# A change to a kernel

A Trainium2 kernel in Tile for eight cores. Each change is traced through the code before it is run; then its result is given, and at the end why.

## The inputs

From the reference program:

~~~python
D_MODEL = 1024
BATCH = 1
SEQ = 1024
DEPTH = 2
N_A_LAYERS = DEPTH // 2
N_B_LAYERS = DEPTH - N_A_LAYERS
RET_HEADS = 4
RET_QK_DIM = D_MODEL // RET_HEADS
RET_V_DIM = 2 * D_MODEL // RET_HEADS
RET_CHUNK = 128
ROPE_BASE = 10000.0
SWA_HEADS = 16
SWA_KV_HEADS = 4
SWA_GROUP = SWA_HEADS // SWA_KV_HEADS
SWA_HEAD_DIM = 64
WINDOW = 128
BLOCK = WINDOW
REL_BUCKETS = 32
REL_MAX_DIST = 128
D_FF = 2816
CONV_WIDTH = 3
NORM_EPS = 1e-6
kernel_name = "yoco_retention_swa_sink_hybrid"
_drawn_inputs = setup_float32
def setup_float32(seed: int = 0) -> dict:
    key = jax.random.key(0)
    ks = jax.random.split(key, 24)
    D, F = D_MODEL, D_FF
    nrm = lambda k, shape, s: jax.random.normal(k, shape, jnp.float32) * s
    ret_in_cols = 2 * RET_HEADS * RET_QK_DIM + 2 * RET_HEADS * RET_V_DIM
    return {
        "x": nrm(ks[0], (BATCH, SEQ, D), 1.0),
        "c": nrm(ks[1], (BATCH, D), 1.0),
        "norm_g": 1.0 + nrm(ks[2], (DEPTH, 4, D), 0.05),
        "ada_w": nrm(ks[3], (DEPTH, D, 6 * D), 0.1 * D ** -0.5),
        "ada_b": nrm(ks[4], (DEPTH, 6 * D), 0.01),
        "ret_w_in": nrm(ks[5], (N_A_LAYERS, D, ret_in_cols), D ** -0.5),
        "ret_w_out": nrm(ks[6], (N_A_LAYERS, RET_HEADS * RET_V_DIM, D), (RET_HEADS * RET_V_DIM) ** -0.5),
        "kv_norm_g": 1.0 + nrm(ks[7], (D,), 0.05),
        "kv_ada_w": nrm(ks[8], (D, 2 * D), 0.1 * D ** -0.5),
        "kv_ada_b": nrm(ks[9], (2 * D,), 0.01),
        "kv_w": nrm(ks[10], (D, 2 * SWA_KV_HEADS * SWA_HEAD_DIM), D ** -0.5),
        "swa_w_q": nrm(ks[11], (N_B_LAYERS, D, SWA_HEADS * SWA_HEAD_DIM), D ** -0.5),
        "swa_w_o": nrm(ks[12], (N_B_LAYERS, SWA_HEADS * SWA_HEAD_DIM, D), (SWA_HEADS * SWA_HEAD_DIM) ** -0.5),
        "swa_sinks": nrm(ks[13], (N_B_LAYERS, SWA_HEADS), 0.5),
        "rel_bias": nrm(ks[14], (REL_BUCKETS, SWA_HEADS), 0.5),
        "ffn_w_up": nrm(ks[15], (DEPTH, D, 2 * F), D ** -0.5),
        "ffn_conv_w": nrm(ks[16], (DEPTH, CONV_WIDTH, 2 * F), CONV_WIDTH ** -0.5),
        "ffn_conv_b": nrm(ks[17], (DEPTH, 2 * F), 0.01),
        "ffn_w_down": nrm(ks[18], (DEPTH, F, D), F ** -0.5),
    }
def setup_float32(seed=0):
    import zlib
    import numpy as np
    out = dict(_drawn_inputs(seed))
    spreads = {}
    factors = {'swa_sinks': 8.0, 'ffn_conv_b': 4.106}
    for name, (base, spread) in spreads.items():
        noise = np.random.default_rng([zlib.crc32(name.encode()), seed]).standard_normal(out[name].shape)
        drawn = base * np.exp(spread * noise) if base else spread * noise
        out[name] = __import__('jax').numpy.asarray(drawn.astype(out[name].dtype))
    for name, factor in factors.items():
        out[name] = (out[name] * factor).astype(out[name].dtype)
    return out
def setup_inputs():
    return {k: jnp.asarray(v).astype(jnp.bfloat16) for k, v in setup_float32(0).items()}
~~~

## The kernel

This version passes the check below. Parts that the changes do not touch are left out, as marked.

~~~python
import heapq
import math
import einops
import numpy as np
import ml_dtypes
from concourse import mybir, bass
from concourse.libnrt import PhysicalAddress, logical_to_physical_core_id
from concourse.kernels.custom_comms.operand import DstId, remote_transfer
BF = mybir.dt.bfloat16
F32 = mybir.dt.float32
I32 = mybir.dt.int32
AF = mybir.ActivationFunctionType
OP = mybir.AluOpType
# ... lines 14 to 52 left out
            oh[32, j] = -1e30
    return oh.astype(NB)
def _peers(arm):
    me = arm.logical % 8
    base = arm.logical - me
    ph = [PhysicalAddress.from_phys(logical_to_physical_core_id(base + r, arm.node_id_4, trn_type="TRN2")) for r in range(8)]
    return me, [DstId(rid=p.rid, pnc=p.pnc) for p in ph]
_BONUS = {'f00': 3.8, 'f10': 5.0, 'gg0': 87.2, 'n00': 55.4, 'n10': -55.4, 'n20': -149.8, 'out0': -23.7, 'p00': -50.9, 'p10': 117.9, 'p20': 99.3, 'p30': 79.4, 'qk0': 53.7, 'ra0': 1.3, 'ro0': -2.8, 'sw0': 14.5, 'vv0': 4.6, 'p01': 23.7, 'ra1': 40.5, 'n01': 19.0, 'mods2': -14.3, 'out1': -71.2, 'vv1': 68.2, 'prep': 37.0, 'p11': 97.8, 'sw1': -17.7, 'p21': 47.7, 'n11': 46.3, 'ro1': 51.8, 'p31': -54.7, 'f11': -0.0, 'gg1': -11.3, 'qk1': 0.2, 'n21': 123.8, 'f01': -0.9}
class _View:
    def __init__(self, t, chain, p0, pn, idx, dt):
        self.t, self.chain, self.p0, self.pn, self.idx, self.dt = t, chain, p0, pn, idx, dt
        self._m = None
    def __getitem__(self, s):
        if not isinstance(s, tuple):
            s = (s,)
        p = s[0]
        a, b, _ = p.indices(self.pn)
        return _View(self.t, self.chain + [("get", s)], self.p0 + a, b - a, self.idx[s[1:]] if len(s) > 1 else self.idx, self.dt)
    def rearrange(self, pat, **kw):
        l, r = pat.split("->")
        q = l.strip().split(" ", 1)[1] + " -> " + r.strip().split(" ", 1)[1]
        return _View(self.t, self.chain + [("rearrange", pat, kw)], self.p0, self.pn, einops.rearrange(self.idx, q, **kw), self.dt)
    def unsqueeze(self, d):
        return _View(self.t, self.chain + [("unsqueeze", d)], self.p0, self.pn, np.expand_dims(self.idx, d - 1), self.dt)
    def broadcast_to(self, shape):
        return _View(self.t, self.chain + [("broadcast_to", shape)], self.p0, self.pn, np.broadcast_to(self.idx, shape[1:]), self.dt)
# ... lines 79 to 89 left out
    def real(self):
        a = self.t.real()[:]
        for c in self.chain:
            if c[0] == "get":
                a = a[c[1]]
            elif c[0] == "rearrange":
                a = a.rearrange(c[1], **c[2])
            elif c[0] == "unsqueeze":
                a = a.unsqueeze(c[1])
            elif c[0] == "broadcast_to":
                a = a.broadcast_to(c[1])
            else:
                a = a.bitcast(c[1])
        return a
_SEQ = {}
_FREE_ORDER = ("pT", "sb", "dg", "s", "kr")
class _Tile:
    def __init__(self, pool, shape, dt, name, tag, bufs, psum):
        self.pool, self.shape, self.dt, self.name, self.tag, self.bufs, self.psum = pool, shape, dt, name, tag, bufs, psum
        seqs = _SEQ.setdefault(id(pool), {})
        self.fsize = int(np.prod(shape[1:]))
        self._idx = np.arange(self.fsize).reshape(shape[1:])
        self.key = (id(pool), tag)
        self._r = None
        self.acc = []
        self.left = 0
        self.held = False
        self.lastpe = None
        self.seq = seqs.setdefault(tag, [0, 0])
        self.num = self.seq[0]
        self.seq[0] += 1
    def real(self):
        if self._r is None:
            self._r = self.pool.tile(list(self.shape), self.dt, name=self.name, tag=self.tag, bufs=self.bufs)
        return self._r
    def __getitem__(self, s):
        v = _View(self, [], 0, self.shape[0], self._idx, self.dt)
        if s == slice(None):
# ... lines 128 to 142 stand in the diff
        deps = set(after)
        tiles = set()
        for write, vs in ((False, ins), (True, outs)):
            for v in vs:
                t, m = v.t, v.mask()
                tiles.add(t)
                for (j, w, p0, pn, m2) in t.acc:
                    if j != i and (w or write) and p0 < v.p0 + v.pn and v.p0 < p0 + pn and j not in deps and (m & m2).any():
                        deps.add(j)
        for write, vs in ((False, ins), (True, outs)):
            for v in vs:
                v.t.acc.append((i, write, v.p0, v.pn, v.mask()))
        if eng == "PE":
            for v in outs:
                if v.t.lastpe is not None:
                    deps.add(v.t.lastpe)
                v.t.lastpe = i
        o.deps, o.succ, o.tiles = deps, [], tiles
        self.ops.append(o)
        return i
    def schedule(self):
        ops = self.ops
# ... lines 165 to 170 left out
        for i in range(len(ops) - 1, -1, -1):
            o = ops[i]
            o.prio = o.dur + o.lat + o.occ + max((ops[s].prio + (0.15 if ops[s].eng != o.eng else 0.06) for s in o.succ), default=0.0)
        for o in ops:
            o.prio += self.bonus.get(o.stage, 0.0)
        ready = {}
        engt = {}
# ... lines 178 to 184 stand in the diff
        order = []
        now = 0.0
        left = len(ops)
        heapq.heappush(events, (0.0, -1, -1))
        for o in ops:
            engt.setdefault(o.eng, 0.0)
        while left or events:
# ... lines 192 to 201 left out
            while events and events[0][0] <= now + 1e-9:
                _, k2, i2 = heapq.heappop(events)
                todo.append((k2, i2))
            for kind, i in todo:
                if kind == 1:
                    for t in ops[i].tiles:
                        t.left -= 1
# ... lines 209 to 215 stand in the diff
                best = None
                for i in ready[e]:
                    o = ops[i]
                    if best is not None and o.prio <= ops[best].prio:
                        continue
                    need = {}
                    for t in o.tiles:
                        if not t.held:
                            need[t.key] = need.get(t.key, 0) + 1
                            if slots.get(t.key, 0) + need[t.key] > t.bufs or (not t.psum and t.tag not in _FREE_ORDER and t.num > t.seq[1] + need[t.key] - 1):
                                break
                    else:
                        best = i
# ... lines 229 to 235 stand in the diff
                        t.seq[1] += 1
                        slots[t.key] = slots.get(t.key, 0) + 1
                o.start, o.end = now, now + o.dur
                engt[e] = o.end
                if o.occ:
                    d0 = max(o.end + 0.5, dma[0])
# ... lines 242 to 247 stand in the diff
                for s in o.succ:
                    q = ops[s]
                    r = o.end if e == "PE" == q.eng else o.end + o.lat + (0.15 if q.eng != e else (0.12 if e == "DVE" else 0.06))
                    q.ready = max(q.ready, r)
                    q.npred -= 1
                    if q.npred == 0:
                        heapq.heappush(events, (q.ready, 2, s))
        return order
# ... lines 256 to 261 stand in the diff
    def __getattr__(self, meth):
        eng = getattr(self.eng, meth)
        def call(*args, **kw):
            first = list(args)
            isv = lambda a: isinstance(a, _View)
            outs = [kw[k] for k in ("out", "accum_out") if isv(kw.get(k))]
            ins = [v for k, v in kw.items() if k not in ("out", "accum_out") and isv(v)]
# ... lines 269 to 273 left out
            nm = self.name
            if nm == "PE":
                mov = kw["rhs"] if "rhs" in kw else args[1]
                dur = max(mov.n if "rhs" in kw else mov.pn, 50) / 1950.0 + 0.003
            elif nm == "ACT":
                ap = sum(0.093 for k in ("scale", "bias") if isv(kw.get(k)))
                dur = (0.055 if args_psum(kw) else 0.094) + n * 0.000833 + ap
            elif nm == "POOL":
                dur = 0.1 + n * 0.00125
            else:
# ... lines 284 to 291 left out
                dur = 0.075 + n * rate / 1000 + (0.06 if any(isv(kw.get(k)) for k in ("scalar", "scalar1")) else 0)
            lat = 0.0
            if nm == "PE":
                lat = 0.06
            elif nm == "ACT":
                lat = 0.05
            def emit():
                eng(*[a.real() if isv(a) else a for a in args], **{k: (v.real() if isv(v) else v) for k, v in kw.items()})
            return self.rec.add(nm, emit, ins, outs, dur, lat, meth)
        return call
def kernel(tc, ins, outs):
    from contextlib import ExitStack
    nc = tc.nc
    out = outs[0]
    pid = nc.sync.partition_id()
    ph_ = pid // 2
    pe_ = pid % 2
# ... lines 309 to 314 stand in the diff
        def tile(self, shape, dt, name, tag=None, bufs=1):
            self.n += 1
            return _Tile(self.pool, shape, dt, name, tag or f"{name}", bufs, self.psum)
    with ExitStack() as es:
        K = Pool(es.enter_context(tc.sbuf_pool(name="k", bufs=1)))
        PS = Pool(es.enter_context(tc.psum_pool(name="ps", bufs=1)), True)
        DR = es.enter_context(tc.tile_pool(name="dr", bufs=1, space=bass.MemoryType.DRAM))
        def r2(shape, dt, name, tag=None, bufs=2):
            return K.tile(shape, dt, name, tag or name, bufs)
        def mmt():
            return PS.tile([128, 512], F32, "mm", "mm", 5)
        def mit(shape, dt=F32):
            return PS.tile(shape, dt, "mi", "mi", 2)
        def load(dst, src, nbytes=None):
# ... lines 329 to 338 left out
            return ap.rearrange("(k p) n -> p k n", p=128)
        def rows(ap):
            return ap.rearrange("(j p) -> j p", p=128)
        agb = [[K.tile([128, 8, 256], BF, f"agb{c}{f}") for f in range(2)] for c in range(2)]
# ... lines 343 to 352 stand in the diff
        ada_w = ins["ada_w"]
        wm1 = K.tile([128, 8, 256], BF, "wm1", "w4")
        load(wm1[:], kp(ada_w[0, :, bass.ds(pid * 256, 256)]))
        xr = K.tile([128, 1024], BF, "xr", "xrkT")
        for c in range(2):
            load(xr[64 * c:64 * c + 64, :], ins["x"][0, bass.ds(pid * 64 + 512 * c, 64), :])
# ... lines 359 to 361 left out
        ri = ins["ret_w_in"]
        wret = K.tile([128, 10240], BF, "wret")
        w_qk, w_v, w_g = (wret[:, 2048 * i:2048 * i + 2048].rearrange("p (k n) -> p k n", k=8) for i in range(3))
        w_ro = wret[:, 6144:8192].rearrange("p (k n) -> p k n", k=2)
        rot = wret[:, 8192:10240].rearrange("p (k n) -> p k n", k=2)
        load(w_qk, kp(ri[0, :, bass.ds(pe_ * 1024 + ph_ * 256, 256)]))
        load(w_v, kp(ri[0, :, bass.ds(pid * 256 + 2048, 256)]))
# ... lines 369 to 374 stand in the diff
        P.memset(onef[:], 1.0)
        cc_box = []
        def send(dst, src, nbytes, **kw):
            def emit():
                s = next(cc_box[1])
                d = dst.real()
                inc = cc_box[0].remote_dma_broadcast_einops(d, src.real(), remote_sem=s, **kw)
                cc_box[0].wait_inc(s, inc, acquire=[d])
# ... lines 383 to 389 left out
        def pair(dsts, src, lat):
            def emit():
                s = next(cc_box[1])
                cc = cc_box[0]
                for arm in tc.SwitchCoreId([mybir.EngineType.Pool], n=128):
                    me, ph = _peers(arm)
                    cc.remote_dma_fused([
                        remote_transfer(dst_ids=[ph[me ^ 1]], dma_engine_mask=0xff00, remote_sem=s.sem, src=src.real(), dst=dsts[me % 2].real()),
                        remote_transfer(dst_ids=[ph[me]], dma_engine_mask=0x00ff, remote_sem=s.sem, src=src.real(), dst=dsts[me % 2].real())])
                cc.wait_inc(s, 16, acquire=[d.real() for d in dsts])
            rec.add("POOL", emit, [src], list(dsts), 0.4, 0.4, "pair", occ=lat)
# ... lines 401 to 415 left out
        A.activation(out=ec[:], in_=pc[:], func=AF.Exp, scale=-1.0)
        V.tensor_scalar(out=ec[:], in0=ec[:], scalar1=1.0, scalar2=None, op0=OP.add)
        V.reciprocal(out=ec[:], in_=ec[:])
        V.tensor_tensor(out=sc[:], in0=pc[:], in1=ec[:], op=OP.mult)
# ... lines 420 to 428 left out
        V.tensor_copy(out=ms1[:], in_=pm[:])
        send(md1[:], ms1[:], 1024, repeat="R p f -> S p R f")
        xT = []
        for c in range(2):
            px = mit([128, 8, 64], BF)
            for k in range(8):
                T.transpose(px[:, k, :], xr[64 * c:64 * c + 64, k * 128:(k + 1) * 128], ident[64 * c:64 * c + 64, 64 * c:64 * c + 64])
            t = K.tile([128, 8, 64], BF, f"xT{c}")
            V.tensor_copy(out=t[:], in_=px[:])
            xT.append(t)
        vb = K.tile([128, 112], F32, "vb")
        pv = mit([128, 112], BF)
# ... lines 441 to 460 stand in the diff
                fs = slice(4 * f, 4 * f + 4)
                h = r2([128, 4, 64], BF, f"h{f}")
                if a is None:
                    V.tensor_tensor(out=h[:], in0=xT[c][:, fs, :], in1=bck(rs, 4), op=OP.mult)
                else:
                    xa = r2([128, 4, 64], BF, f"xa{f}")
                    V.tensor_tensor(out=xa[:], in0=xT[c][:, fs, :], in1=a[:, fs, :], op=OP.mult)
                    V.tensor_tensor(out=xa[:], in0=xa[:], in1=bck(rs, 4), op=OP.mult)
                    V.tensor_tensor(out=h[:], in0=xa[:], in1=sh[:, fs, :], op=OP.add)
                hsrc.append(h[:])
                allgather(agb[c][f], h[:].rearrange("p k r -> p (k r)"))
# ... lines 472 to 484 stand in the diff
            load(dst, src)
        wm2 = K.tile([128, 12288], BF, "wm2", "wbig")
        wm2v = wm2[:].rearrange("p (k n) -> p k n", k=8)
        def late_loads(stage, g):
            if stage == 0:
# ... lines 490 to 532 left out
        def load_ffn(l, src=None):
# ... lines 534 to 563 left out
        def mods2():
# ... lines 565 to 585 left out
            gv = lambda l, i: vb[:, 48 + (l * 4 + i) * 8:48 + (l * 4 + i) * 8 + 8]
# ... lines 587 to 604 left out
        vr, sg, oT = {}, {}, {}
        Rps = PS.tile([128, 2, 256], F32, "Rps")
        def ret_qk(c):
            e = []
            for t in range(2):
                ps = mmt()
# ... lines 611 to 617 stand in the diff
            t1 = r2([128, 512], BF, "rt1", bufs=1)
            t2 = r2([128, 512], BF, "rt2", bufs=1)
            V.tensor_tensor(out=q[:, 0, :], in0=e[0][:], in1=co, op=OP.mult)
            V.tensor_tensor(out=t2[:], in0=e[0][:], in1=si, op=OP.mult)
            V.tensor_tensor(out=t1[:], in0=e[1][:], in1=si, op=OP.mult)
            V.tensor_tensor(out=q[:, 1, :], in0=e[1][:], in1=co, op=OP.mult)
# ... lines 624 to 628 left out
        def ret_vg(c):
            v = r2([128, 4, 256], BF, "vrow")
            pt = mit([128, 4, 256], BF)
            for t in range(2):
                ps = mmt()
# ... lines 634 to 643 stand in the diff
        def ret_g(c):
            s = r2([128, 2, 512], BF, "sg")
            for t in range(2):
                ps = mmt()
                for k in range(8):
# ... lines 649 to 655 stand in the diff
            sg[c] = s
            if c == 0:
                late_loads(3, s[0:1, 0, 0:1])
# ... lines 659 to 667 stand in the diff
                ps = mmt()
                for t in range(2):
                    T.matmul(ps[:, 0:128], lhsT=kk[:, t, bs], rhs=q[:, t, bs], start=(t == 0), stop=(t == 1))
# ... lines 671 to 742 stand in the diff
                    T.matmul(ps[:], lhsT=w_ro[:, t, k * 128:(k + 1) * 128], rhs=o[:, t, :], start=(t == 0), stop=(t == 1))
                evac_y(c, ps, k)
        def post(c, gg):
            sqs, yg = [], []
            y = r2([128, 8, 64], BF, "yy")
            for f in range(2):
                fs = slice(4 * f, 4 * f + 4)
                t4 = r2([128, 4, 256], BF, f"t4{f}", bufs=1)
                yf = y[:, fs, :].rearrange("p k r -> p (k r)")
                V.tensor_tensor(out=t4[:], in0=a2b[c][f][:, 0:4, :], in1=a2b[c][f][:, 4:8, :], op=OP.add)
# ... lines 753 to 759 stand in the diff
            rs = rms(sqs)
            for f in range(2):
                fs = slice(4 * f, 4 * f + 4)
                V.tensor_tensor(out=g[:, fs, :], in0=g[:, fs, :], in1=bck(rs, 4), op=OP.mult)
                V.tensor_tensor(out=xT[c][:, fs, :], in0=xT[c][:, fs, :], in1=g[:, fs, :], op=OP.add)
        def ffn(l, c, halo):
            act = []
            for t in range(3):
                n = 128 if t < 2 else 96
                uc = []
                for g in range(2):
# ... lines 771 to 781 left out
                    A.activation(out=x[0:n, :], in_=ps[0:n, :], func=AF.Identity, scale=w[2], bias=w[3])
                    V.scalar_tensor_tensor(out=x[0:n, :], in0=u[0:n, 0:512], scalar=w[0], in1=x[0:n, :], op0=OP.mult, op1=OP.add)
                    V.scalar_tensor_tensor(out=x[0:n, :], in0=u[0:n, 1:513], scalar=w[1], in1=x[0:n, :], op0=OP.mult, op1=OP.add)
                    uc.append(x)
                a = r2([128, 512], BF, f"fa{t}")
                e = r2([128, 512], F32, "eb", bufs=1)
# ... lines 788 to 794 stand in the diff
                ps = mmt()
                for t, (a, n) in enumerate(act):
                    T.matmul(ps[:], lhsT=w_dn[l][0:n, t, k * 128:(k + 1) * 128], rhs=a[0:n, :], start=(t == 0), stop=(t == 2))
# ... lines 798 to 800 left out
        kqb = K.tile([128, 2], F32, "kqb")
        kT = K.tile([128, 1152], BF, "kT", "xrkT")
        qT = K.tile([128, 1024], BF, "qT")
        vv = K.tile([128, 8, 64], BF, "vv")
        def swa_prep():
# ... lines 806 to 808 left out
            bs = K.tile([128, 2, 384], BF, "bs")
# ... lines 810 to 816 left out
            def st(h):
# ... lines 818 to 831 left out
            pb = mit([128, 2])
# ... lines 833 to 837 left out
            V.tensor_scalar(out=kqb[:, 1:2], in0=pb[:, 1:2], scalar1=0.125, scalar2=None, op0=OP.mult)
            for k in range(8):
                V.tensor_scalar(out=w_kq[:, k, 0:128], in0=w_kq[:, k, 0:128], scalar1=M["akv"][:, k:k + 1], scalar2=None, op0=OP.mult)
                V.tensor_scalar(out=w_kq[:, k, 128:256], in0=w_kq[:, k, 128:256], scalar1=M["aq"][:, k:k + 1], scalar2=None, op0=OP.mult)
        def swa(c):
            ps = mmt()
# ... lines 844 to 857 stand in the diff
            A.activation(out=qT[:, 512 * c:512 * c + 512], in_=ps[:], func=AF.Identity, bias=kqb[:, 1:2], scale=0.125)
            ops = mmt()
            for bp in range(2):
# ... lines 861 to 864 left out
                pp = K.tile([128, 2, 2, 256], BF, "pp", "pp", 2)
                for h in range(2):
                    ps = mmt()
                    pv = ps[:].rearrange("p (b j) -> p b j", b=2)
                    for b in range(2):
                        gb = 4 * c + 2 * bp + b
# ... lines 871 to 884 left out
                for b in range(2):
                    gb = 4 * c + 2 * bp + b
                    h0 = 1 if gb == 0 else 0
                    pt = mit([128, 2, 2, 128], BF)
                    for h in range(2):
                        V.tensor_scalar(out=pp[:, b, h, 128 * h0:256], in0=pp[:, b, h, 128 * h0:256], scalar1=sm[:, b, h:h + 1], scalar2=None, op0=OP.mult)
# ... lines 891 to 903 stand in the diff
                evac_y(c, ps, k)
        def output(c):
            ot = mit([128, 4, 128], BF)
# ... lines 907 to 913 stand in the diff
                    o_ = out[0, 512 * c:512 * c + 512, 512 * kh + 256 * f:512 * kh + 256 * f + 256].rearrange("(R r) f -> r R f", r=64)
                    src = agb[c][f][64 * kh:64 * kh + 64, :, :]
                    rec.add("SP", lambda o_=o_, src=src: nc.sync.dma_start(out=o_, in_=src.real()), [src], [], 0.45, 1.5, "ostore", occ=0.8)
        halo = [K.tile([128, 2, 3, 2], BF, f"halo{l}") for l in range(2)]
        for l in range(2):
            P.memset(halo[l][:], 0.0)
        def st(name, f, *a):
# ... lines 921 to 946 left out
        rec.bonus = _BONUS
        order = rec.schedule()
        for t in shared:
            t.real()
        nsem = sum(1 for o in rec.ops if o.nm in ("send", "pair"))
        nc.scalar.preload_act_table_set("natural_log_exp_and_others")
        cc = es.enter_context(tc.collective(replica_groups=G, shared_outs=[t.real()[:] for t in shared], sems=nsem))
# ... lines 954 to 958 stand in the diff
~~~

## The check

Each version is built for the chip and then run in the instruction-level simulator with its race detector on. The run must end, and the outputs must be finite and agree with the reference within bounds. A version can fail by a data race, a semaphore race, a deadlock, NaN or inf, wrong values, a read of memory that it has not written, or a refusal by the build. The simulator fills memory that was never written with NaN and refuses most reads of bytes that still belong to an earlier tile. Tile gives a tile its slot at its first write; tiles of one tag take their slots in the order in which the code first writes them, while other ready work may be reordered; a deadlock over slots is found when the kernel is built.

## Change 1, to the kernel above

~~~diff
--- before.py
+++ after.py
@@ -128,15 +128,19 @@
             return v
         return v[s]
 class _Op:
-    __slots__ = ("eng", "emit", "ins", "outs", "dur", "lat", "deps", "succ", "prio", "npred", "start", "end", "tiles", "nm", "xdeps", "ready", "occ", "stage")
+    __slots__ = ("eng", "emit", "ins", "outs", "dur", "lat", "deps", "succ", "prio", "npred", "start", "end", "tiles", "nm", "xdeps", "ready", "occ", "stage", "alts", "seq", "cols")
 class _Rec:
     def __init__(self):
         self.ops = []
         self.stage = ""
         self.bonus = {}
+        self.dry = False
     def add(self, eng, emit, ins, outs, dur, lat=0.0, nm="", after=(), occ=0.0):
+        if self.dry:
+            return (eng, emit, ins, outs, dur, lat, nm)
         o = _Op()
         o.occ = occ
+        o.alts = None
         o.stage = self.stage
         o.eng, o.emit, o.ins, o.outs, o.dur, o.lat, o.nm = eng, emit, ins, outs, dur, lat, nm
         i = len(self.ops)
@@ -178,7 +182,8 @@
         for i, o in enumerate(ops):
             o.ready = 0.0
             if o.npred == 0:
-                ready.setdefault(o.eng, []).append(i)
+                for e in (o.alts or (o.eng,)):
+                    ready.setdefault(e, []).append(i)
         events = []
         slots = {}
         dma = [0.0]
@@ -209,7 +214,8 @@
                         if t.left == 0:
                             slots[t.key] -= 1
                 elif kind == 2:
-                    ready.setdefault(ops[i].eng, []).append(i)
+                    for e in (ops[i].alts or (ops[i].eng,)):
+                        ready.setdefault(e, []).append(i)
             for e in engt:
                 if engt[e] > now + 1e-9 or not ready.get(e):
                     continue
@@ -229,7 +235,11 @@
                 if best is None:
                     continue
                 o = ops[best]
-                ready[e].remove(best)
+                for e2 in (o.alts or (e,)):
+                    ready[e2].remove(best)
+                if o.alts:
+                    o.eng = e
+                    o.emit, o.dur, o.lat = o.alts[e]
                 for t in o.tiles:
                     if not t.held:
                         t.held = True
@@ -242,6 +252,7 @@
                     dma[0] = d0 + o.occ
                     o.end = dma[0]
                 order.append(best)
+                o.seq = len(order)
                 left -= 1
                 heapq.heappush(events, (o.end, 0, best))
                 heapq.heappush(events, (o.end + o.lat + 0.05, 1, best))
@@ -256,6 +267,50 @@
 def args_psum(kw):
     v = kw.get("in_")
     return isinstance(v, _View) and v.t.psum
+def _warm_slots(rec, order, lo, hi):
+    pe = [rec.ops[i] for i in order if rec.ops[i].eng == "PE"]
+    busy = [(o.start, o.start + o.dur) for o in pe]
+    end = max(b for _, b in busy)
+    out = []
+    tick = 3.41
+    done = [(a, (b - a) * 1950) for a, b in busy]
+    prev = lo
+    for a, b in busy + [(end, end)]:
+        t = prev + 0.1
+        while t + 0.35 < a and t < hi:
+            if t >= lo:
+                cols = sum(c for s, c in done if t - tick < s <= t) + sum(c for s, c in out if t - tick < s)
+                if cols < 3600:
+                    out.append((t, 512))
+                    t += 0.3
+                    continue
+            t += 0.2
+        prev = max(prev, b)
+    return [t for t, _ in out]
+class _Any:
+    def __init__(self, rec, v, a):
+        self.rec, self.v, self.a = rec, v, a
+    def _both(self, fv, fa):
+        n0 = len(self.rec.ops)
+        self.rec.dry = True
+        dv = fv()
+        da = fa()
+        self.rec.dry = False
+        i = self.rec.add("ACT", da[1], da[2], da[3], da[4], da[5], da[6])
+        o = self.rec.ops[i]
+        o.alts = {"DVE": (dv[1], dv[4], dv[5]), "ACT": (da[1], da[4], da[5])}
+        return i
+    def copy(self, out, in_):
+        return self._both(lambda: self.v.tensor_copy(out=out, in_=in_), lambda: self.a.activation(out=out, in_=in_, func=AF.Copy))
+    def bias(self, out, in_, b):
+        return self._both(lambda: self.v.tensor_scalar(out=out, in0=in_, scalar1=b, scalar2=None, op0=OP.add),
+                          lambda: self.a.activation(out=out, in_=in_, func=AF.Identity, bias=b))
+    def scale(self, out, in_, s):
+        return self._both(lambda: self.v.tensor_scalar(out=out, in0=in_, scalar1=s, scalar2=None, op0=OP.mult),
+                          lambda: self.a.activation(out=out, in_=in_, func=AF.Copy, scale=s))
+    def square(self, out, in_):
+        return self._both(lambda: self.v.tensor_tensor(out=out, in0=in_, in1=in_, op=OP.mult),
+                          lambda: self.a.activation(out=out, in_=in_, func=AF.Square))
 class _Eng:
     def __init__(self, rec, name, eng):
         self.rec, self.name, self.eng = rec, name, eng
@@ -309,6 +364,7 @@
     rec = _Rec()
     _SEQ.clear()
     V, A, P, T = (_Eng(rec, n, e) for n, e in (("DVE", nc.vector), ("ACT", nc.scalar), ("POOL", nc.gpsimd), ("PE", nc.tensor)))
+    X = _Any(rec, V, A)
     class Pool:
         def __init__(self, pool, psum=False):
             self.pool, self.psum, self.n = pool, psum, 0
@@ -343,10 +399,10 @@
         a2b = [[K.tile([128, 8, 256], BF, f"a2b{c}{f}") for f in range(2)] for c in range(2)]
         ysd = [[K.tile([128, 8, 4, 64], BF, f"ysd{c}{f}") for f in range(2)] for c in range(2)]
         qkr = [[ysd[c][e][:].rearrange("p s k r -> p (s k r)")[:, 0:1024].rearrange("p (t r) -> p t r", t=2) for e in range(2)] for c in range(2)]
-        stx = [K.tile([128, 2, 8], F32, f"str{c}") for c in range(2)]
+        stx = [[K.tile([128, 2, 4], F32, f"str{c}{f}") for f in range(2)] for c in range(2)]
         md1 = K.tile([128, 8, 2], F32, "md1")
         md2 = K.tile([128, 8, 12], F32, "md2")
-        shared = sum(agb + a2b + ysd, []) + stx + [md1, md2]
+        shared = sum(agb + a2b + ysd + stx, []) + [md1, md2]
         ident = const(np.eye(128, dtype=NB), "ident")
         c8 = K.tile([8, 128], BF, "c8")
         load(c8[:], ins["c"][0].rearrange("(k p) -> k p", p=128))
@@ -369,6 +425,8 @@
         hsrc = []
         ones = K.tile([128, 128], BF, "ones")
         P.memset(ones[:], 1.0)
+        wtile = K.tile([128, 512], BF, "wtile")
+        P.memset(wtile[:], 1.0)
         eps = K.tile([128, 1], F32, "eps")
         P.memset(eps[:], EPS)
         onef = K.tile([128, 1], F32, "onef")
@@ -441,20 +499,14 @@
         T.transpose(pv[:], VB[:], ident[0:112, 0:112])
         V.tensor_copy(out=vb[:], in_=pv[:])
         def expand(src, name, eng=P):
-            t = K.tile([128, 8, 64], BF, name, {"gg_f1": "a_m0", "s_f1": "s_m0"}.get(name, name))
+            t = K.tile([128, 8, 64], BF, name, {"gg_f1": "gg_m0", "s_f1": "s_f0"}.get(name, name))
             eng.tensor_copy(out=t[:], in_=src.unsqueeze(2).broadcast_to([128, 8, 64]))
             return t
-        mod0 = K.tile([128, 48], F32, "mod0")
-        V.tensor_tensor(out=mod0[:, 0:16], in0=md1[:].rearrange("p a b -> p (a b)"), in1=vb[:, 0:16], op=OP.add)
-        aM0 = K.tile([128, 8], F32, "aM0")
-        V.scalar_tensor_tensor(out=aM0[:], in0=mod0[:, 8:16], scalar=1.0, in1=vb[:, 48:56], op0=OP.add, op1=OP.mult)
-        a_m0 = expand(aM0[:], "a_m0", V)
-        s_m0 = expand(mod0[:, 0:8], "s_m0", V)
         def norm_send(c, a, sh):
             sqs = []
             for f in range(2):
                 sq = r2([128, 4, 64], BF, f"sq{f}")
-                A.activation(out=sq[:], in_=xT[c][:, 4 * f:4 * f + 4, :], func=AF.Square)
+                X.square(out=sq[:], in_=xT[c][:, 4 * f:4 * f + 4, :])
                 sqs.append(sq)
             rs = rms(sqs)
             for f in range(2):
@@ -472,13 +524,28 @@
         def hk(c, k):
             return agb[c][k // 4][:].rearrange("p r (k s) -> p r k s", k=4)[:, :, k % 4, :]
         for c in range(2):
-            norm_send(c, a_m0, s_m0)
+            norm_send(c, None, None)
         gate(w_g[0:1, 0, 0:1], hsrc[1][0:1, 0, 0:1])
         load(w_g, kp(ri[0, :, bass.ds(pid * 256 + 4096, 256)]))
         caus = const(np.triu(np.ones((128, 128), NB)), "caus")
         rot_d = nc.inline_tensor(_rot_tables(), name="rot")
         gate(rot[0:1, 0, 0:1], hsrc[1][0:1, 0, 0:1])
         load(rot, rot_d[bass.ds(pid, 1), :, :, :].rearrange("o p a b -> p (o a) b"))
+        mod0 = K.tile([128, 48], F32, "mod0")
+        V.tensor_tensor(out=mod0[:, 0:16], in0=md1[:].rearrange("p a b -> p (a b)"), in1=vb[:, 0:16], op=OP.add)
+        aM0 = K.tile([128, 8], F32, "aM0")
+        V.scalar_tensor_tensor(out=aM0[:], in0=mod0[:, 8:16], scalar=1.0, in1=vb[:, 48:56], op0=OP.add, op1=OP.mult)
+        sh0 = K.tile([128, 8], BF, "sh0")
+        V.tensor_copy(out=sh0[:], in_=mod0[:, 0:8])
+        rbias = K.tile([128, 6], F32, "rbias")
+        for i, w in enumerate((w_qk, w_v, w_g)):
+            pb = mit([128, 2])
+            for t in range(2):
+                for k in range(8):
+                    T.matmul(pb[:, t:t + 1], lhsT=w[:, k, t * 128:(t + 1) * 128], rhs=sh0[:, k:k + 1], start=(k == 0), stop=(k == 7))
+            V.tensor_copy(out=rbias[:, 2 * i:2 * i + 2], in_=pb[:])
+            for k in range(8):
+                X.scale(out=w[:, k, :], in_=w[:, k, :], s=aM0[:, k:k + 1])
         def gload(dst, src, g):
             sl = tuple([slice(0, 1)] + [0] * (dst.idx.ndim - 1) + [slice(0, 1)])
             gate(dst[sl], g)
@@ -611,7 +678,7 @@
                 for k in range(8):
                     T.matmul(ps[:], lhsT=w_qk[:, k, t * 128:(t + 1) * 128], rhs=hk(c, k), start=(k == 0), stop=(k == 7))
                 u = r2([128, 512], BF, f"qe{t}")
-                A.activation(out=u[:], in_=ps[:], func=AF.Copy)
+                X.bias(out=u[:], in_=ps[:], b=rbias[:, t:t + 1])
                 e.append(u)
             q = r2([128, 2, 512], BF, "qrot")
             co, si = rot[:, 0, 512 * c:512 * c + 512], rot[:, 1, 512 * c:512 * c + 512]
@@ -634,10 +701,10 @@
                 for k in range(8):
                     T.matmul(ps[:], lhsT=w_v[:, k, t * 128:(t + 1) * 128], rhs=hk(c, k), start=(k == 0), stop=(k == 7))
                 u = r2([128, 512], BF, f"qe{t}")
-                A.activation(out=u[:], in_=ps[:], func=AF.Copy)
+                X.bias(out=u[:], in_=ps[:], b=rbias[:, 2 + t:3 + t])
                 for b in range(4):
                     T.transpose(pt[:, b, t * 128:(t + 1) * 128], u[:, 128 * b:128 * b + 128], ident[:])
-            A.activation(out=v[:], in_=pt[:], func=AF.Copy)
+            X.copy(out=v[:], in_=pt[:])
             vr[c] = v
             if c == 0:
                 late_loads(2, v[0:1, 0, 0:1])
@@ -649,7 +716,7 @@
                     T.matmul(ps[:], lhsT=w_g[:, k, t * 128:(t + 1) * 128], rhs=hk(c, k), start=(k == 0), stop=(k == 7))
                 gc = r2([128, 512], BF, "gc")
                 e = r2([128, 512], F32, "eb", bufs=1)
-                V.tensor_scalar(out=gc[:], in0=ps[:], scalar1=-40.0, scalar2=None, op0=OP.max)
+                V.tensor_scalar(out=gc[:], in0=ps[:], scalar1=rbias[:, 4 + t:5 + t], scalar2=-40.0, op0=OP.add, op1=OP.max)
                 sg_ = r2([128, 512], BF, "sgm")
                 sigmoid(sg_[:], gc[:], None, e[:])
                 V.tensor_tensor(out=s[:, t, :], in0=gc[:], in1=sg_[:], op=OP.mult)
@@ -659,9 +726,9 @@
         RbP = [None]
         def ret_attn(c):
             q, kk = qkr[c]
-            op_ = [mmt(), mmt()]
             o = r2([128, 2, 512], BF, "oT")
             o2 = r2([128, 2, 512], BF, "o2", bufs=1)
+            oT[c] = o
             for b in range(4):
                 bs = slice(128 * b, 128 * b + 128)
                 gb = c * 4 + b
@@ -671,72 +738,75 @@
                 s = r2([128, 128], BF, "s", bufs=8)
                 V.tensor_tensor(out=s[:], in0=ps[:, 0:128], in1=caus[:], op=OP.mult)
                 Rb = RbP[0]
+                po = mmt()[:, 0:256].rearrange("p (d r) -> p d r", d=2)
                 for d in range(2):
                     ds_ = slice(128 * d, 128 * d + 128)
-                    T.matmul(op_[d][:, bs], lhsT=vr[c][:, b, ds_], rhs=s[:], start=True, stop=(gb == 0))
+                    T.matmul(po[:, d, :], lhsT=vr[c][:, b, ds_], rhs=s[:], start=True, stop=(gb == 0))
                     if gb:
                         for t in range(2):
-                            T.matmul(op_[d][:, bs], lhsT=Rb[:, t, ds_], rhs=q[:, t, bs], start=False, stop=(t == 1))
+                            T.matmul(po[:, d, :], lhsT=Rb[:, t, ds_], rhs=q[:, t, bs], start=False, stop=(t == 1))
                 if gb < 7:
                     pk = mit([128, 256], BF)
                     for t in range(2):
                         T.transpose(pk[:, 128 * t:128 * t + 128], kk[:, t, bs], ident[:])
                     kr = r2([128, 256], BF, "kr", bufs=7)
-                    A.activation(out=kr[:], in_=pk[:], func=AF.Copy)
+                    X.copy(out=kr[:], in_=pk[:])
                     for t in range(2):
                         T.matmul(Rps[:, t, :], lhsT=kr[:, 128 * t:128 * t + 128], rhs=vr[c][:, b, :], start=(gb == 0 and t == 0),
                                  stop=(gb == 6), skip_group_check=True)
                     Rb = r2([128, 2, 256], BF, "Rb")
-                    V.tensor_copy(out=Rb[:], in_=Rps[:])
+                    X.copy(out=Rb[:], in_=Rps[:])
                     RbP[0] = Rb
-                for d in range(2):
-                    A.activation(out=o[:, d, bs], in_=op_[d][:, bs], func=AF.Copy)
-                V.tensor_tensor(out=o2[:, :, bs], in0=o[:, :, bs], in1=o[:, :, bs], op=OP.mult)
-            st = mit([128, 4, 2])
-            for b in range(4):
-                bs = slice(128 * b, 128 * b + 128)
-                for i, src in enumerate((o, o2)):
-                    for d in range(2):
-                        T.matmul(st[:, b, i:i + 1], lhsT=src[:, d, bs], rhs=ones[:, 0:1], start=(d == 0), stop=(d == 1))
-            ss = r2([128, 8], F32, "ss")
-            V.tensor_copy(out=ss[:], in_=st[:].rearrange("p a b -> p (a b)"))
-            pair([stx[c][:, e, :] for e in range(2)], ss[:], 0.03)
-            V.tensor_tensor(out=o[:], in0=o[:], in1=sg[c][:], op=OP.mult)
-            oT[c] = o
+                X.copy(out=o[:, :, bs], in_=po)
+                X.square(out=o2[:, :, bs], in_=o[:, :, bs])
+                if b % 2:
+                    hf = b // 2
+                    hs = slice(256 * hf, 256 * hf + 256)
+                    st = mit([128, 2, 2])
+                    for b2 in range(2):
+                        bs2 = slice(256 * hf + 128 * b2, 256 * hf + 128 * b2 + 128)
+                        for i, src in enumerate((o, o2)):
+                            for d in range(2):
+                                T.matmul(st[:, i, b2:b2 + 1], lhsT=src[:, d, bs2], rhs=ones[:, 0:1], start=(d == 0), stop=(d == 1))
+                    ss = r2([128, 4], F32, "ss", bufs=4)
+                    V.tensor_copy(out=ss[:], in_=st[:].rearrange("p a b -> p (a b)"))
+                    pair([stx[c][hf][:, e, :] for e in range(2)], ss[:], 0.03)
+                    V.tensor_tensor(out=o[:, :, hs], in0=o[:, :, hs], in1=sg[c][:, :, hs], op=OP.mult)
         def evac_y(c, ps, k):
             dst = ysd[c][k // 4][:, :, k % 4, :]
             src = ps[:].rearrange("p (s r) -> p s r", s=8)
-            A.activation(out=dst, in_=src, func=AF.Copy)
+            X.copy(out=dst, in_=src)
             if k % 4 == 3:
                 alltoall(a2b[c][k // 4], ysd[c][k // 4][:].rearrange("p s k r -> p s (k r)"))
         def ret_out(c):
-            S = r2([128, 4, 2], F32, "S")
-            V.tensor_tensor(out=S[:].rearrange("p a b -> p (a b)"), in0=stx[c][:, 0, :], in1=stx[c][:, 1, :], op=OP.add)
-            V.tensor_scalar(out=S[:], in0=S[:], scalar1=1.0 / 512, scalar2=None, op0=OP.mult)
-            v = r2([128, 4], F32, "gv")
-            V.tensor_tensor(out=v[:], in0=S[:, :, 0], in1=S[:, :, 0], op=OP.mult)
-            V.tensor_tensor(out=v[:], in0=S[:, :, 1], in1=v[:], op=OP.subtract)
-            V.tensor_scalar(out=v[:], in0=v[:], scalar1=0.0, scalar2=None, op0=OP.max)
-            y = r2([128, 4], F32, "gy")
-            A.activation(out=y[:], in_=v[:], func=AF.Ln, bias=eps[:])
-            A.activation(out=y[:], in_=y[:], func=AF.Exp, scale=-0.5)
-            nm = r2([128, 4], F32, "nm")
-            V.scalar_tensor_tensor(out=nm[:], in0=S[:, :, 0], scalar=-1.0, in1=y[:], op0=OP.mult, op1=OP.mult)
-            pr, pn = mmt(), mmt()
-            for src, pp in ((y, pr), (nm, pn)):
-                for b in range(4):
-                    d = r2([128, 128], BF, "dg", bufs=4)
-                    V.tensor_scalar(out=d[:], in0=ident[:], scalar1=src[:, b:b + 1], scalar2=None, op0=OP.mult)
-                    T.matmul(pp[:, 128 * b:128 * b + 128], lhsT=ones[:], rhs=d[:], start=True, stop=True)
-            rb_ = r2([128, 512], BF, "rbb", bufs=1)
-            nb_ = r2([128, 512], BF, "nbb", bufs=1)
-            A.activation(out=rb_[:], in_=pr[:], func=AF.Copy)
-            A.activation(out=nb_[:], in_=pn[:], func=AF.Copy)
             o = oT[c]
-            for d in range(2):
-                V.tensor_tensor(out=o[:, d, :], in0=o[:, d, :], in1=rb_[:], op=OP.mult)
-                V.tensor_tensor(out=sg[c][:, d, :], in0=sg[c][:, d, :], in1=nb_[:], op=OP.mult)
-                V.tensor_tensor(out=o[:, d, :], in0=o[:, d, :], in1=sg[c][:, d, :], op=OP.add)
+            for hf in range(2):
+                hs = slice(256 * hf, 256 * hf + 256)
+                S = r2([128, 2, 2], F32, "S")
+                V.tensor_tensor(out=S[:].rearrange("p a b -> p (a b)"), in0=stx[c][hf][:, 0, :], in1=stx[c][hf][:, 1, :], op=OP.add)
+                nmu = r2([128, 2], F32, "nmu")
+                V.tensor_scalar(out=nmu[:], in0=S[:, 0, :], scalar1=-1.0 / 512, scalar2=None, op0=OP.mult)
+                v = r2([128, 2], F32, "gv")
+                V.tensor_tensor(out=v[:], in0=nmu[:], in1=nmu[:], op=OP.mult)
+                V.scalar_tensor_tensor(out=v[:], in0=S[:, 1, :], scalar=1.0 / 512, in1=v[:], op0=OP.mult, op1=OP.subtract)
+                V.tensor_scalar(out=v[:], in0=v[:], scalar1=0.0, scalar2=None, op0=OP.max)
+                y = r2([128, 2], F32, "gy")
+                A.activation(out=y[:], in_=v[:], func=AF.Ln, bias=eps[:])
+                A.activation(out=y[:], in_=y[:], func=AF.Exp, scale=-0.5)
+                nm = r2([128, 2], F32, "nm")
+                V.tensor_tensor(out=nm[:], in0=nmu[:], in1=y[:], op=OP.mult)
+                pr = mmt()[:].rearrange("p (i r) -> p i r", i=2)
+                for i, src in enumerate((y, nm)):
+                    for b in range(2):
+                        d = r2([128, 128], BF, "dg", bufs=4)
+                        V.tensor_scalar(out=d[:], in0=ident[:], scalar1=src[:, b:b + 1], scalar2=None, op0=OP.mult)
+                        T.matmul(pr[:, i, 128 * b:128 * b + 128], lhsT=ones[:], rhs=d[:], start=True, stop=True)
+                rn = r2([128, 2, 256], BF, "rn")
+                X.copy(out=rn[:], in_=pr)
+                bc = lambda i: rn[:, i, :].unsqueeze(1).broadcast_to([128, 2, 256])
+                V.tensor_tensor(out=o[:, :, hs], in0=o[:, :, hs], in1=bc(0), op=OP.mult)
+                V.tensor_tensor(out=sg[c][:, :, hs], in0=sg[c][:, :, hs], in1=bc(1), op=OP.mult)
+                V.tensor_tensor(out=o[:, :, hs], in0=o[:, :, hs], in1=sg[c][:, :, hs], op=OP.add)
             for k in range(8):
                 ps = mmt()
                 for t in range(2):
@@ -753,7 +823,7 @@
                 V.tensor_tensor(out=t4[:, 0:2, :], in0=t4[:, 0:2, :], in1=t4[:, 2:4, :], op=OP.add)
                 V.tensor_tensor(out=yf, in0=t4[:, 0, :], in1=t4[:, 1, :], op=OP.add)
                 sq = r2([128, 4, 64], BF, f"sq{f}")
-                A.activation(out=sq[:], in_=y[:, fs, :], func=AF.Square)
+                X.square(out=sq[:], in_=y[:, fs, :])
                 sqs.append(sq)
             g = r2([128, 8, 64], BF, "yg")
             V.tensor_tensor(out=g[:], in0=y[:], in1=gg[:], op=OP.mult)
@@ -788,7 +858,7 @@
                 sg_ = r2([128, 512], BF, "sgm")
                 V.tensor_scalar(out=uc[0][0:n, :], in0=uc[0][0:n, :], scalar1=-40.0, scalar2=None, op0=OP.max)
                 sigmoid(sg_[0:n, :], uc[0][0:n, :], None, e[0:n, :])
-                V.tensor_tensor(out=a[0:n, :], in0=uc[0][0:n, :], in1=uc[1][0:n, :], op=OP.mult)
+                P.tensor_tensor(out=a[0:n, :], in0=uc[0][0:n, :], in1=uc[1][0:n, :], op=OP.mult)
                 V.tensor_tensor(out=a[0:n, :], in0=a[0:n, :], in1=sg_[0:n, :], op=OP.mult)
                 act.append((a, n))
             for k in range(8):
@@ -844,14 +914,14 @@
             for k in range(8):
                 T.matmul(ps[:], lhsT=w_kq[:, k, 0:128], rhs=hk(c, k), start=(k == 0), stop=(k == 7))
             kv = r2([128, 512], BF, "kv", "fa0")
-            A.activation(out=kv[:], in_=ps[:], func=AF.Identity, bias=kqb[:, 0:1])
+            X.bias(out=kv[:], in_=ps[:], b=kqb[:, 0:1])
             pd = mmt()
             T.matmul(pd[:], lhsT=dup[0:64, :], rhs=kv[0:64, :], start=True, stop=True)
-            A.activation(out=kT[:, 128 + 512 * c:640 + 512 * c], in_=pd[:], func=AF.Copy)
+            X.copy(out=kT[:, 128 + 512 * c:640 + 512 * c], in_=pd[:])
             pt = mit([128, 4, 64], BF)
             for b in range(4):
                 T.transpose(pt[:, b, :], kv[64:128, 128 * b:128 * b + 128], ident[64:128, 64:128])
-            V.tensor_copy(out=vv[:, 4 * c:4 * c + 4, :], in_=pt[:])
+            X.copy(out=vv[:, 4 * c:4 * c + 4, :], in_=pt[:])
             ps = mmt()
             for k in range(8):
                 T.matmul(ps[:], lhsT=w_kq[:, k, 128:256], rhs=hk(c, k), start=(k == 0), stop=(k == 7))
@@ -891,13 +961,13 @@
                         for f in range(h0, 2):
                             T.transpose(pt[:, h, f, :], pp[:, b, h, 128 * f:128 * f + 128], ident[:])
                     pT = r2([128, 2, 2, 128], BF, "pT")
-                    A.activation(out=pT[:, :, h0:2, :], in_=pt[:, :, h0:2, :], func=AF.Copy)
+                    X.copy(out=pT[:, :, h0:2, :], in_=pt[:, :, h0:2, :])
                     for h in range(2):
                         for f in range(h0, 2):
                             T.matmul(ops[64 * h:64 * h + 64, 256 * bp + 128 * b:256 * bp + 128 * b + 128], lhsT=vv[:, gb - 1 + f, :], rhs=pT[:, h, f, :],
                                      start=(f == h0), stop=(f == 1))
             oo = r2([128, 512], BF, "oo", "sgm")
-            A.activation(out=oo[:], in_=ops[:], func=AF.Copy)
+            X.copy(out=oo[:], in_=ops[:])
             for k in range(8):
                 ps = mmt()
                 T.matmul(ps[:], lhsT=w_so[:, k * 128:(k + 1) * 128], rhs=oo[:], start=True, stop=True)
@@ -907,7 +977,7 @@
             for k in range(8):
                 T.transpose(ot[64 * (k // 4):64 * (k // 4) + 64, k % 4, :], xT[c][:, k, :], ident[:])
             ob = r2([128, 512], BF, "ob", "yg")
-            A.activation(out=ob[:], in_=ot[:].rearrange("p a b -> p (a b)"), func=AF.Copy)
+            X.copy(out=ob[:], in_=ot[:].rearrange("p a b -> p (a b)"))
             for f in range(2):
                 allgather(agb[c][f], ob[:, 256 * f:256 * f + 256])
                 for kh in range(2):
@@ -954,5 +1024,18 @@
         cc_box += [cc, iter(cc.sems)]
         ET = mybir.EngineType
         with nc.allow_low_precision(reason="bf16 activations"), tc.manual_schedule(engines={ET.PE, ET.Activation, ET.DVE, ET.Pool, ET.SP}):
-            for i in order:
-                rec.ops[i].emit()
+            rp = [o for o in rec.ops if Rps in o.tiles]
+            r0, r1 = min(o.start for o in rp), max(o.end for o in rp)
+            items = [(rec.ops[i].start, 1, n, rec.ops[i].emit) for n, i in enumerate(order)]
+            wsrc = [o for o in rec.ops if wm1 in o.tiles and o.eng == "SP"][0]
+            t0 = max(o.end for o in rec.ops if ones in o.tiles and o.eng == "POOL") + 0.3
+            dumm = {}
+            def warm(w):
+                if w not in dumm:
+                    dumm[w] = PS.pool.tile([128, 512], F32, name=f"warm{w}", tag="Rps", bufs=1)
+                nc.tensor.matmul(dumm[w][:], lhsT=ones.real()[:], rhs=wtile.real()[:], start=True, stop=True)
+            for w, lo, hi in ((0, t0, r0 - 0.5), (1, r1 + 0.5, 1e9)):
+                for n, t in enumerate(_warm_slots(rec, order, lo, hi)):
+                    items.append((t, 0, n, lambda w=w: warm(w)))
+            for it in sorted(items, key=lambda x: x[:3]):
+                it[3]()
~~~

### Trace

1. Hunks in diff order.
 - `_Op`/`_Rec`: slots `alts`, `seq`, `cols`; a `dry` mode that returns a tuple.
 - `schedule`: an operation with `alts` stands in two ready lists; on issue it leaves both and takes one engine's emit.
 - `_warm_slots`, `_Any`: filler times, and copy/bias/scale/square on DVE or ACT.
 - `stx`: four tiles [128,2,4] F32 instead of two [128,2,8].
 - `wtile` [128,512] BF, memset on POOL.
 - `expand` tags: `gg_f1` on `gg_m0`, `s_f1` on `s_f0`.
 - Layer 0 norm without modulation; weights scaled in place; `rbias` [128,6] added at evacuation.
 - `ret_attn`/`ret_out`: per-block PSUM `po`, statistics per half, four `pair` calls instead of two.
 - Many copies become `X`; one FFN multiply moves to POOL.
 - Emission: filler matmuls into tag `Rps`, merged by start time.

2. Dual engine choice. `for e2 in (o.alts or (e,)): ready[e2].remove(best)`. Can one operation issue twice? It is appended to both lists and removed from both before the next engine is examined, so no. `_both` records once, with the same views in and out on either engine, so its tiles and dependences hold for both.

3. Modulation folded into weights. Before: h = x·rs·a + sh. After: h = x·rs, with W·a and a bias Wᵀsh. The bias matmul reads `w` first; the scale writes the same view later in the record, so the WAR edge is drawn by `add`. `aM0` and `sh0` come from `mod0[:, 0:16]`, written just above. For i=0, t=0 then t=1, each column group runs k=0..7 and stops before the next start clears the bank's bits. Finished data stays, as the Trainium skill says on PSUM that a first matmul clears bits and not data. Columns 0..5 of `rbias` are written, and read at t, 2+t, 4+t. The values agree.

4. Attention. Block gb=0: d=0 starts and stops, d=1 starts and stops. Block gb=3: start with `s`, then t=0,1 accumulate for d=0, then the same for d=1. One group is open at a time; `lastpe` keeps PE order inside the tile. `po` is 2×128 F32 = 1024 bytes, within one bank. Last block gb=7 skips `Rps`.

5. Statistics. `st` [128,2,2] holds (i, block). `ss` is four floats; `pair` writes `stx[c][hf][:, e, :]`, four floats per side. S[:,0] is the sum and S[:,1] the squares; nmu = −sum/512; v = sq/512 − nmu²; nm = nmu·y. This is the earlier formula. `nsem` counts pairs, so the semaphores grow with the calls. `o` is multiplied by `sg` after `st` reads it, through recorded edges.

6. Operands. The POOL multiply has both inputs in SBUF, hence no PSUM access. ACT `Copy` takes a [128,1] F32 scale, and an `Identity` ACTIVATE takes pointer scale and bias. `bc(i)` broadcasts an SBUF tile, legal as a DVE input.

7. Tags. `gg_f1` follows `gg_m0` and `s_f1` follows `s_f0` in one slot each. Their creation order lies partly in lines left out; the scheduler's slot count covers the reuse it sees.

8. Filler bank. `warm0` is limited to starts below `r0 - 0.5`, `warm1` to starts above `r1 + 0.5`. Tag `Rps` has one slot of 2 KiB. First writes come in the order warm0, Rps, warm1, each after the last recorded use of the one before. Does this cycle? PE writes warm0 before its own Rps matmul and nothing later is awaited, so no.

9. Who writes `wtile` before the first filler? The fillers are not in `rec`, so the memset of `wtile` has no successor: its priority is its duration, 0.1 + 512×0.00125 = 0.74, plus a stage bonus. The early stage is "" in `_Rec`, for which `_BONUS` has no entry. `ones` lies on the rms chain and has a far greater priority.

10. Times on POOL. `ones` takes 0.1 + 128×0.00125 = 0.26. Of the POOL work in the printed lines, also ready at 0 are `eps` (0.101), `onef` (0.101) and two `halo` memsets of 12 elements (0.115 each), which have consumers deep in the kernel and so beat 0.74. `ones` precedes `eps`, because the matmul with `ones` feeds the Ln with `eps`. The consumer of `onef` is in lines left out. With it, these memsets alone put `wtile` at ones.end + 0.433 at the earliest; if `onef` had no consumer, at ones.end + 0.331.

11. Filler start: `t0` = ones.end + 0.3, then `t = prev + 0.1` gives ones.end + 0.4. The test `t + 0.35 < a` needs the first PE operation after about 1.01; PE first needs loaded data, and a load's modelled completion adds at least 0.5 plus occupancy and latency, so the slot is plausibly free. The sum of columns is 0 < 3600, so a filler is placed at ones.end + 0.4.

12. The merge sorts by start: filler at +0.40, `wtile` memset at +0.433 or later. `warm` then calls `wtile.real()` and emits a matmul reading a tile whose memset has not yet been written in program order. No recorded edge prevents this, and `t0` looks only at `ones`. The order is a fixed build-time result, not a race.

13. Weighing: the arithmetic, semaphores and `Rps` rotation close. The exposed place is the first filler's read of `wtile`, earlier in emission than its memset by at least about 0.03 if `onef` is live. The forecast is a read of never-written memory, with doubt from the hidden consumer of `onef` and the small margin.

Verdict before the run: it reads memory that it has not written, or goes out of bounds (chance of passing: 48 in 100).

### Result

The version read memory that it had not written, or went out of bounds.

~~~text
concourse.bass_interp.WorkerFailure: Worker process crashed during simulation: 1 (exit code 1), 3 (exit code 1), 4 (exit code 1), 5 (exit code 1), 6 (exit code 1), 7 (exit code 1), 8 (exit code 1)
Worker 1 raised RuntimeError: Attempt to read data for sbuf tensor wtile_142 (id: 30) accessed memory that's uninitialized
(The other workers' errors are in this exception's `raised`, and on stderr.)
~~~

## Trying a fix

Step 12 found it: worker 1's unwritten SBUF tensor `wtile_142` is `wtile`, which the first filler reads before its memset is emitted. A repair must make `t0` follow that memset too, because the same bound also sets where the merge places every filler before `Rps`.

~~~diff
--- before.py
+++ after.py
@@ -1029,5 +1029,5 @@
             items = [(rec.ops[i].start, 1, n, rec.ops[i].emit) for n, i in enumerate(order)]
             wsrc = [o for o in rec.ops if wm1 in o.tiles and o.eng == "SP"][0]
-            t0 = max(o.end for o in rec.ops if ones in o.tiles and o.eng == "POOL") + 0.3
+            t0 = max(o.end for o in rec.ops if (ones in o.tiles or wtile in o.tiles) and o.eng == "POOL") + 0.3
             dumm = {}
             def warm(w):
~~~

The first filler now starts at least 0.4 after both memsets end, so the merge emits both first and Tile can order the reads after them. The later fillers start after `r1`, far past the idle POOL time in which the memset fits. No slot or semaphore is added. The risk is a second fault in the reworked attention, tags or pairs that the early stop hid; the arithmetic of steps 3 to 5 holds, so passing is likely. Chance of passing: 81 in 100.

The patched version passed the check.

The pass confirms that bounding the first fillers by the `wtile` memset cures the fault; the patched version was not run on a chip. It places no filler of the first group earlier than that bound. The try's "must make `t0` follow" is too strong: emitting the memset ahead of the sorted items would also do. The forecast's idle POOL time rests on left-out operations, and the second group's bound `r1 + 0.5` still names no memset; `max(t0, r1 + 0.5)` would state it.

## Why change 1 failed

The deciding rule comes from the code: emission order follows modelled start times, and nothing ties the first filler to the memset of `wtile`, since `t0` covers only the memset of `ones`. Tile can order a read only after a write already emitted. Before the change every operation emitted here stood in `rec`, where `add` drew the edge from each write to its readers.

A chip would likely suffer nothing, not run: the fillers' results are never read, and the first `Rps` matmul has `start` true, which by the Trainium skill's PSUM page clears the bank's bits.

The trace in hindsight. Steps 9 to 12 decided it. Recounted: 0.1 + 512×0.00125 = 0.74; 0.26 for `ones`; two of 0.10125 plus two of 0.115 make 0.4325; the filler stands at 0.3 + 0.1 = 0.4. Step 10 rested on a left-out consumer of `onef`, and counted only POOL work in the printed lines; without `onef` its own count gives 0.331, and by that count the first filler would come after the memset. Step 11's free PE slot was an estimate. The failing run settles that some filler preceded the memset, not the margin of about 0.03. Step 7 leaned on left-out creation order; the patched version, which keeps those tags, passed.

To carry over. When instructions are merged into a recorded schedule by time stamp without being recorded, check that the writer of every operand they read is emitted before them, by their start bound or by an explicit placement, since no recorded edge will place that writer first.
